# A change to a kernel

A Trainium2 kernel in raw Bass. Each change is traced through the code before it is run; then its result is given, and at the end why.

## The inputs

From the reference program:

~~~python
D_MODEL = 1024
BATCH = 1
SEQ = 256
DEPTH = 2
HEAD_DIM = 64
D_MIX = D_MODEL
RWKV_HEADS = (3 * D_MIX) // (8 * HEAD_DIM)
D_RWKV = RWKV_HEADS * HEAD_DIM
ATTN_HEADS = (3 * D_MIX) // (8 * HEAD_DIM)
D_ATTN = ATTN_HEADS * HEAD_DIM
D_CONV = D_MIX - D_RWKV - D_ATTN
DECAY_LORA = 32
ICLR_LORA = 32
GATE_LORA = 64
CONV_WIDTH = 31
DILATED_PATTERNS = ((128, 1), (512, 4), (2048, 16))
ATTN_BLOCK = 128
D_FF = 2816
NORM_EPS = 1e-6
RWKV_GN_EPS = 64e-5
CONV_LN_EPS = 1e-5
D_SHIFT = 3 * D_RWKV + DECAY_LORA + ICLR_LORA + GATE_LORA
D_IN = D_SHIFT + 3 * D_ATTN + 2 * D_CONV
DEPTH_2 = 1
D_MIX_2 = D_MODEL
ATTN_WIDTH = D_MIX_2 // 2
CONV_WIDTH_2 = D_MIX_2 // 4
POOL_WIDTH = D_MIX_2 - ATTN_WIDTH - CONV_WIDTH_2
N_ATTN_HEADS = ATTN_WIDTH // HEAD_DIM
POOL_WINDOWS = (2, 4, 8, 16)
N_POOL_GROUPS = len(POOL_WINDOWS)
POOL_GROUP = POOL_WIDTH // N_POOL_GROUPS
CONV_K = 3
MOBA_BLOCK = 256
MOBA_TOP_K = 3
NUM_BUCKETS = 32
MAX_DISTANCE = 1024
LN_EPS = 1e-5
NEG_INF = -1e30
def setup_inputs(seed=0):
    out = dict(first_inputs(seed))
    for name, value in second_inputs(seed + 1).items():
        if name != "x":
            out[name + "_2"] = value
    return out
def setup_inputs(seed=0):
    import zlib
    import numpy as np
    out = dict(_drawn_inputs(seed))
    spreads = {}
    factors = {'rwkv_w2': 4.036,
     'rwkv_k_k': 3.358,
     'rwkv_ln_b': 7.518,
     'attn_q_norm': 5.203,
     'attn_k_norm': 5.025,
     'conv_dw_b': 3.351,
     'conv_ln_b': 7.426,
     'ln1_g_2': 2.835}
    for name, (base, spread) in spreads.items():
        noise = np.random.default_rng([zlib.crc32(name.encode()), seed]).standard_normal(out[name].shape)
        drawn = base * np.exp(spread * noise) if base else spread * noise
        out[name] = __import__('jax').numpy.asarray(drawn.astype(out[name].dtype))
    for name, factor in factors.items():
        out[name] = (out[name] * factor).astype(out[name].dtype)
    return out
~~~

## The kernel

This version passes the check below. Parts that the changes do not touch are left out, as marked.

~~~python
from contextlib import ExitStack
import numpy as np
import concourse.bass as bass
from concourse import mybir
F32 = mybir.dt.float32
F32R = mybir.dt.float32r
ALU = mybir.AluOpType
ACT = mybir.ActivationFunctionType
AX = mybir.AxisListType.X
P = 128
SEQ, D, DEPTH = 256, 1024, 2
NT = SEQ // P
# ... lines 13 to 19 left out
NH1, NH2 = 6, 8
# ... lines 21 to 33 left out
assert GROUPS == 11 and NCH == 23 and DEPTH == 2
R, K, V, LORA, AQ, AK, AV, CU, CG = 0, 3, 6, 9, 10, 13, 16, 19, 21
# ... lines 36 to 40 left out
    rows, at = {}, 0
# ... lines 42 to 50 left out
def constants():
# ... lines 52 to 59 left out
    parts = {
# ... lines 61 to 70 left out
        "scan": np.broadcast_to(f(np.arange(SEQ) % CHUNK != 0), (P, SEQ)),
# ... lines 72 to 79 left out
    parts["poolw"] = np.concatenate(
        [np.concatenate([np.broadcast_to(1.0 / np.minimum(pos, w), (64, SEQ)) for w in pair], 0)
         for pair in ((2, 4), (8, 16))], 1)
    at, cols = 0, {}
# ... lines 84 to 92 left out
    hot = np.zeros((33, 384), np.float32)
    hot[bucket, np.arange(384)] = (d >= 0)
    hot[32] = np.where(d < 0, NEG, 0.0)
    heads = f(np.arange(12 * 64)[None, :] // 64 == np.arange(12)[:, None])
    return packed, cols, hot, heads
# ... lines 98 to 122 left out
SIGNALS = {
    "gain_picked": 1, "gain_psum": 1, "gain_ready": 1, "rows_picked": 1, "params_psum": 1, "params_ready": 1,
    "mu_ready": 1, "half_done": 9, "squares_done": 12, "half_mean": 6, "rms_root": 6, "normed": 6, "turned": 12,
    "h_high": 48, "h_low": 48, "prod_done": 22, "ff_high": 22, "mix_high": 4, "mix_low": 4, "gu_mm": 44,
    "low_copied": 88, "summed": 88, "silu_done": 22, "ff_ready": 22, "x_updated": 12, "proj_ready": 0,
# ... lines 128 to 130 left out
    "bonus_mm": 1, "bonus_ready": 1, "qk_sq": 1, "qk_sum": 1, "qk_root": 1, "qk_inv": 1, "k_rows": 1, "k_spread": 1,
    "k_ready": 1, "tok_mm": 10, "tok_copied": 8, "v_centred": 2, "a_mm": 2, "d_ready": 2, "mats_mm": 6,
    "mats_ready": 6, "dt_ready": 3, "inv_seed": 1, "copy_mm": 27, "add_mm": 15, "copy_done": 27, "add_done": 15,
    "pav_mm": 2, "pav_done": 2, "mat_mm": 2, "mat_done": 2, "sa_mm": 4, "sa_done": 4, "st_mm": 3, "st_done": 3,
    "cend_ready": 3, "y_mm": 2, "y_sq": 2, "y_gated": 2, "gn_var": 2, "gn_root": 2, "gn_rows": 2, "gn_spread": 2,
    "mixr_ready": 2, "score_mm": 6, "biased": 6, "maxed": 6, "exp_done": 12, "p_ready": 6, "pt_mm": 6, "pt_done": 6,
    "av_mm": 6, "mixa_ready": 3, "conv_sig": 1, "conv_acc": 1, "cl_mean": 1, "cl_sq": 1, "cl_var": 1, "cl_root": 1,
    "cl_ready": 1, "mixc_ready": 2, "pool_ready": 0, "pool_mm": 0, "taps_act": 0, "taps_picked": 0, "lag_done": 0,
    "taps_done": 0, "stats_ready": 0,
}
def build(nc, a, out):
    packed_cols = constants()[1]
    ctx = ExitStack()
    with ctx:
        def sb(name, shape):
            return ctx.enter_context(nc.sbuf_tensor(name, shape, F32))
        loaded = {n: ctx.enter_context(nc.semaphore(f"loaded_{n}")) for n in SLOTS}
        high = {n: ctx.enter_context(nc.semaphore(f"high_{n}")) for n in SLOTS}
        split = {n: ctx.enter_context(nc.semaphore(f"split_{n}")) for n in SLOTS}
        used = {n: ctx.enter_context(nc.semaphore(f"used_{n}")) for n in KINDS}
        ident_in = ctx.enter_context(nc.semaphore("ident_in"))
        consts_in = ctx.enter_context(nc.semaphore("consts_in"))
        x_in = ctx.enter_context(nc.semaphore("x_in"))
        rows_in = ctx.enter_context(nc.semaphore("rows_in"))
        wpool_in = ctx.enter_context(nc.semaphore("wpool_in"))
        second_in = ctx.enter_context(nc.semaphore("second_in"))
        tab_in = ctx.enter_context(nc.semaphore("tab_in"))
        tab_ones = ctx.enter_context(nc.semaphore("tab_ones"))
        tab_psum = ctx.enter_context(nc.semaphore("tab_psum"))
        tab_turned = ctx.enter_context(nc.semaphore("tab_turned"))
        biasrow_mm = ctx.enter_context(nc.semaphore("biasrow_mm"))
        spread_ready = ctx.enter_context(nc.semaphore("spread_ready"))
        gain_in = ctx.enter_context(nc.semaphore("gain_in"))
        setup_done = ctx.enter_context(nc.semaphore("setup_done"))
        spread_out = ctx.enter_context(nc.semaphore("spread_out"))
        bias_in = ctx.enter_context(nc.semaphore("bias_in"))
        lora_in = ctx.enter_context(nc.semaphore("lora_in"))
        slot_free = ctx.enter_context(nc.semaphore("slot_free"))
        stored = ctx.enter_context(nc.semaphore("stored"))
        names = """gain_picked gain_psum gain_ready rows_picked params_psum params_ready mu_ready half_done squares_done
            half_mean rms_root normed turned h_high h_low prod_done ff_high mix_high mix_low gu_mm low_copied summed
            silu_done ff_ready x_updated proj_ready dve_link pool_link scaled shifted copied lora_acts lora_mm decay_sig
            iclr_sig gate_copied cum_ready exps_done kk_sq kk_sum kk_root kk_inv kk_rows kk_spread kk_ready rw_ready bonus_sq
            bonus_mm bonus_ready qk_sq qk_sum qk_root qk_inv k_rows k_spread k_ready tok_mm tok_copied v_centred
            a_mm d_ready mats_mm mats_ready dt_ready inv_seed copy_mm add_mm copy_done add_done
# ... lines 176 to 179 left out
        S = {n: ctx.enter_context(nc.semaphore(n)) for n in names}
        past = dict.fromkeys(names, 0)
# ... lines 182 to 188 left out
        cst = sb("cst", [P, list(packed_cols.values())[-1][1]])
        rows = sb("rows", [P, DEPTH, P])
# ... lines 191 to 194 left out
        hot = sb("hot", [33, 384])
# ... lines 196 to 198 left out
        hpair = ctx.enter_context(nc.sbuf_tensor("hT", [P, 2, KC, SEQ], F32R))
# ... lines 200 to 203 left out
        staged = {n: [over_work(f"{n}_{part}", 4096 * i + 2048 * j, 2048) for j, part in enumerate(("hi", "lo"))]
                  for i, n in enumerate(KINDS)}
        ffT = [over_work(f"ff_{part}", 12288 + 1024 * j, 2, 512) for j, part in enumerate(("hi", "lo"))]
        psum = [ctx.enter_context(nc.psum_tensor(f"bank{i}", [P, 512], F32)) for i in range(8)]
# ... lines 208 to 217 left out
        def const(name, parts=slice(0, P)):
            lo, hi = packed_cols[name]
            return cst[parts, lo:hi]
# ... lines 221 to 277 left out
        bias2, o = area(12288, NH2, 2 * P)
        spread = hot[0:NH2, :]
        rows2, o = area(o_ffn + 3072, 2, P)
        tab, o = area(o, 64)
        assert o <= o_ffn + 3584
        wpool, o = area(20184, 2, P)
        assert o <= WORK
        avtok2, o = area(4096, NT, 512)
        logit2, o = area(o, 2, 384)
        probT2, o = area(o, 2, 384)
        cz, o = area(o, 2, SEQ)
        pl, o = area(o, 2, 2, SEQ)
        assert o <= 8192
        rstd = small[:, 0:8]
        eps = {n: small[:, 8 + i:9 + i] for i, n in enumerate(("norm", "gn", "ln", "kk"))}
        amax, anmax, asum, arec = (small[:, 12 + 16 * i:28 + 16 * i].rearrange("p (h t) -> p h t", t=NT)
                                   for i in range(4))
        unused = small[:, 92:93]
        halfsum = small[:, 74:76]
        lnbias = small[:, 93:95]
        lnstat = small[:, 76:88].rearrange("p (a b) -> p a b", a=2)
# ... lines 299 to 308 stand in the diff
        class Chain:
            def __init__(self, eng, sem):
                self.eng, self.sem, self.n = eng, sem, 0
            def __call__(self, ins):
                self.n += 1
                ins.then_inc(self.sem, 1)
                self.eng.wait_ge(self.sem, self.n)
        class Uses:
            def __init__(self, layer):
                self.layer = layer
                self.base = lambda n: sum(FILLS[m][n] for m in range(layer))
                self.n = dict.fromkeys(SLOTS + KINDS, 0)
            def now(self, name, more=0):
                return self.base(name) + (more + self.n[name] + 1)
            def ffn(self, kind):
                for n in SLOTS:
                    self.n[n] += 6 if n.endswith("0") else 5
                for n in KINDS:
                    self.n[n] += ffn_fills(kind)[n]
            def tiles(self):
# ... lines 329 to 340 left out
        for layer in range(DEPTH):
            count = {n: 2 * (6 if n.endswith("0") else 5) for n in SLOTS}
            count |= {n: sum(ffn_fills(last_kind(layer, f))[n] for f in range(2)) for n in KINDS}
# ... lines 344 to 347 left out
        def act_high(act, uses, sl, more=0, more_kind=0, kind=None, cols=2048):
# ... lines 349 to 352 left out
        def dve_low(dve, uses, sl, more=0, kind=None, cols=2048):
# ... lines 354 to 357 left out
        def tile_ready(pe, uses, sl, more=0):
            pe.wait_ge(split[sl], uses.now(sl, more) + 1)
        def products_done(eng, uses, kind, more=0):
# ... lines 361 to 366 left out
        def fill(sp, uses, name, src, more=0):
            n = uses.now(name, more)
            sp.wait_ge(split[name], n)
            sp.sem_inc(slot_free, 1)
            width = src.shape[2]
            dst = slot[name][:, 0:src.shape[1] * width].rearrange("p (c n) -> p c n", n=width)
            sp.dma_start(dst, src).then_inc(loaded[name], 16)
# ... lines 374 to 377 left out
        def sp_ffn(sp, uses, l, wg, g0, wu, u0, wd, last="gate"):
            def gu(g, par_, more=0):
                fill(sp, uses, f"gate{par_}", columns(wg, l, g * 256 + g0), more)
                fill(sp, uses, f"up{par_}", columns(wu, l, g * 256 + u0), more)
            def dn(g, par_, more=0):
                fill(sp, uses, f"down{par_}", krows(wd, l, g * 256), more)
# ... lines 384 to 386 left out
            with sp.Fori(0, LOOPS) as it:
# ... lines 388 to 395 left out
        def sp_proj(sp, uses, l, w, per, starts):
            with sp.Fori(0, 2) as it:
                for j in range(per):
                    fill(sp, uses, PROJ_SLOTS[j], columns(w, l, starts(it, j) * P), it)
            uses.each(PROJ_SLOTS[:per], 2)
        def sp_mix(sp, uses, l, w):
            for n in range(TILES):
                fill(sp, uses, TILE_SLOTS[n], columns(w, l, STARTS[n] * P, P if n == LAST else 256), slots_before(n))
            uses.tiles()
        def sp_out(sp, uses, l, w, slots, pairs_):
            for sl, pair in zip(slots, pairs_):
                fill(sp, uses, sl, krows(w, l, pair * 256))
# ... lines 408 to 411 left out
        def over_groups(eng, body):
            body(0, 0, 0)
            body(1, 1, 0)
            with eng.Fori(0, LOOPS) as it:
                body(it * 2 + 2, 0, it + 1)
                body(it * 2 + 3, 1, it + 1)
            body(10, 0, LOOPS + 1)
        def later(g):
            return not isinstance(g, int) or g >= 2
        def first_group(g, b):
            return isinstance(g, int) and g + b + past["summed"] == 0
        def final(g):
            return isinstance(g, int) and g == GROUPS - 1
        def pe_ffn(pe, uses, f, n_norm, last="gate", gained=True, halves=True):
            b = f * GROUPS
            def wide(g, par_, more=0):
                for q, name in enumerate(("gate", "up")):
                    tile_ready(pe, uses, f"{name}{par_}", more)
                    w = [t_[:, :].rearrange("p (c n) -> p c n", n=256) for t_ in staged[name]]
# ... lines 431 to 436 stand in the diff
                                h_ready(pe, n_norm, c, gained)
                            at = slice(j * P, (j + 1) * P)
                            pe.matmul(bank[:, :], w[0][:, c, at], hpair[:, :, c, :], start=c == 0, stop=False)
                            mm = pe.matmul(bank[:, 0:SEQ], w[1][:, c, at], hT[0][:, c, :], start=False,
                                           stop=c == KC - 1)
                        if j == 0:
                            mm.then_inc(S["gu_mm"], 1)
                    mm.then_inc(used[name], 1)
            def gu(g, par_, more=0):
                if halves:
                    return wide(g, par_, more)
                if later(g):
                    pe.wait_ge(S["ff_ready"], g + (b - 1) + past["ff_ready"])
                for name, bank in (("gate", psum[par_]), ("up", psum[2 + par_])):
                    tile_ready(pe, uses, f"{name}{par_}", more)
                    w = [t_[:, :].rearrange("p (c n) -> p c n", n=256) for t_ in staged[name]]
                    for j in range(2):
                        for c in range(KC):
                            if isinstance(g, int) and g == 0 and name == "gate" and j == 0:
# ... lines 456 to 459 left out
            def down(g, par_, more=0, first=False, final_=False):
# ... lines 461 to 464 left out
                def part(j, t, h):
                    at = slice(j * SEQ + t * P, j * SEQ + (t + 1) * P)
# ... lines 467 to 469 left out
                if final_:
                    for t, h in HALVES:
                        part(0, t, h)
                        mm = part(1, t, h)
                        if (t, h) != HALVES[-1]:
                            mm.then_inc(S["half_done"], 1)
                else:
                    for j in range(2):
                        for t, h in HALVES:
                            mm = part(j, t, h)
# ... lines 480 to 492 left out
        def act_ahead(act, uses, slots=("gate0", "up0")):
            for sl in slots:
                act_high(act, uses, sl)
        def dve_ahead(dve, uses, slots=("gate0", "up0")):
            for sl in slots:
                dve_low(dve, uses, sl)
        def act_ffn(act, uses, f, last):
# ... lines 500 to 502 left out
                    act.wait_ge(S["gu_mm"], g * 2 + (2 * b + q + 1) + past["gu_mm"])
                else:
                    products_done(act, uses, ("gate", "up")[q], g)
                if not first_group(g, b):
                    act.wait_ge(S["summed"], g * 4 + (4 * b + 2 * q + j - 3) + past["summed"])
                act.activation(low[:, q, j * SEQ:(j + 1) * SEQ], psum[2 * q + j][:, SEQ:], ACT.Copy)\
                   .then_inc(S["low_copied"], 1)
            def group(g, par_, more):
                low_half(g, 0, 0)
                low_half(g, 0, 1)
                if not final(g):
                    act_high(act, uses, f"gate{1 - par_}", more + par_, g + 1)
                low_half(g, 1, 0)
                low_half(g, 1, 1)
                act.wait_ge(S["summed"], g * 4 + (4 * b + 2) + past["summed"])
                if later(g):
                    act.wait_ge(S["ff_ready"], g + (b - 1) + past["ff_ready"])
                act.activation(silu[:, par_, :], whole[:, 0, :], ACT.Silu).then_inc(S["silu_done"], 1)
                if not final(g):
                    act_high(act, uses, f"up{1 - par_}", more + par_, g + 1)
# ... lines 523 to 528 stand in the diff
            if later(g) or g + b + past["ff_ready"]:
                dve.wait_ge(S["ff_ready"], g + b + past["ff_ready"])
            dve.tensor_tensor(prod, silu[:, par_, :], up, ALU.mult).then_inc(S["prod_done"], 1)
            dve.wait_ge(S["prod_done"], g + (b + 1) + past["prod_done"])
            if later(g):
                products_done(dve, uses, "down", g - 2)
            dve.tensor_copy(ffT[0][:, par_, :], prod).then_inc(S["ff_high"], 1)
            dve.wait_ge(S["ff_high"], g + (b + 1) + past["ff_high"])
            dve.tensor_tensor(ffT[1][:, par_, :], prod, ffT[0][:, par_, :].bitcast(F32),
                              ALU.subtract).then_inc(S["ff_ready"], 1)
        def dve_ffn(dve, uses, f, last):
            b = f * GROUPS
            def sum_half(g, q, j):
                dve.wait_ge(S["low_copied"], g * 4 + (4 * b + 2 * q + j + 1) + past["low_copied"])
                at = slice(j * SEQ, (j + 1) * SEQ)
                dve.tensor_tensor(whole[:, q, at], psum[2 * q + j][:, 0:SEQ], low[:, q, at], ALU.add)\
                   .then_inc(S["summed"], 1)
            def group(g, par_, more):
                if not first_group(g, b):
                    dve.wait_ge(S["silu_done"], g + b + past["silu_done"])
                sum_half(g, 0, 0)
                sum_half(g, 0, 1)
                if not final(g):
                    dve_low(dve, uses, f"gate{1 - par_}", more + par_)
                sum_half(g, 1, 0)
                sum_half(g, 1, 1)
                dve.wait_ge(S["summed"], g * 4 + (4 * b + 4) + past["summed"])
                dve.wait_ge(S["silu_done"], g + (b + 1) + past["silu_done"])
                dve_hidden(dve, whole[:, 1, :], par_, g, b, uses)
                if not final(g):
                    dve_low(dve, uses, f"up{1 - par_}", more + par_)
                dve_low(dve, uses, f"down{par_}", more, last if final(g) else "down")
            over_groups(dve, group)
            uses.ffn(last)
        def dve_residual(dve, uses, scale, kind, n, halves=HALVES):
            for t, h in halves:
                if (t, h) != HALVES[-1]:
                    dve.wait_ge(S["half_done"], 3 * n + 2 * t + h + 1 + past["half_done"])
                else:
                    products_done(dve, uses, kind, -1)
                xs = x[:, t, h * 512:(h + 1) * 512]
                dve.scalar_tensor_tensor(xs, psum[4 + 2 * t + h][:, :], scale, xs, ALU.mult, ALU.add)\
# ... lines 571 to 580 stand in the diff
                act.wait_ge(S["squares_done"], 4 * n + 2 * t + h + 1 + past["squares_done"])
                if h == 0:
                    act.activation(halfsum[:, t:t + 1], rstd[:, 2 * t:2 * t + 1], ACT.Identity, bias=eps["norm"],
                                   scale=1.0 / D).then_inc(S["half_mean"], 1)
                else:
                    act.wait_ge(S["half_mean"], NT * n + t + 1 + past["half_mean"])
                    act.activation(rstd[:, 4 + t:5 + t], rstd[:, 2 * t + 1:2 * t + 2], ACT.Sqrt,
                                   bias=halfsum[:, t:t + 1], scale=1.0 / D).then_inc(S["rms_root"], 1)
        def dve_norm(dve, n, t, link):
            dve.wait_ge(S["rms_root"], NT * n + t + 1 + past["rms_root"])
            link(dve.reciprocal(rstd[:, 6 + t:7 + t], rstd[:, 4 + t:5 + t]))
            dve.tensor_scalar(hN[:, t, :], x[:, t, :], rstd[:, 6 + t:7 + t], None, ALU.mult)\
               .then_inc(S["normed"], 1)
        def pe_turn(pe, n, src, ready, count=None):
            for t in range(NT):
                if ready == "x_updated":
                    pe.wait_ge(S["x_updated"], 4 * (n - 1) + 2 * t + 2 + past["x_updated"])
                else:
                    pe.wait_ge(S[ready], NT * (n if count is None else count) + t + 1 + past[ready])
                for c in range(KC):
# ... lines 601 to 625 left out
        def pe_proj(pe, uses, per, n_norm, gained=True):
# ... lines 627 to 662 left out
        def pe_out(pe, uses, k, ready, slots, pairs_, steps=range(2)):
# ... lines 664 to 667 left out
            def part(j, t, h):
# ... lines 669 to 672 left out
            if k == 3:
                for t, h in HALVES:
                    part(0, t, h)
                    mm = part(1, t, h)
                    if (t, h) != HALVES[-1]:
                        mm.then_inc(S["half_done"], 1)
            else:
                for j in steps:
                    for t, h in HALVES:
                        mm = part(j, t, h)
# ... lines 683 to 689 left out
        def half(h):
            return slice(64 * (h % 2), 64 * (h % 2) + 64)
# ... lines 692 to 771 left out
        def chunk(k):
            return slice(CHUNK * k, CHUNK * (k + 1))
        def head(h):
            return slice(64 * h, 64 * h + 64)
        def bank_pair(c):
            return c // 2, slice((c % 2) * SEQ, (c % 2 + 1) * SEQ)
        def three(first):
            return [(psum[first][:, :].rearrange("p (a b) -> p a b", a=2), slice(0, 2)),
                    (psum[first + 1][:, 0:SEQ].rearrange("p (a b) -> p a b", a=1), slice(2, 3))]
# ... lines 781 to 801 left out
        def over_heads(inv, n):
            return inv.unsqueeze(2).broadcast_to([P, n, 64])
        def by_head(rows_):
            return rows_.rearrange("p c (a n) -> p (c a) n", a=2)
        def tokens(t):
            return slice(t * P, (t + 1) * P)
        def by_chunk(t, c):
            return slice(t * 192 + c * CHUNK, t * 192 + (c + 1) * CHUNK)
        def parity(a_):
            return a_.rearrange("p c (t k n) -> p k t c n", t=NT, k=2)
        def pe_tile(pe, uses, n, n_norm, parts=(0, 1)):
# ... lines 813 to 829 left out
        def pe_mix(pe, uses, n_norm, l):
# ... lines 831 to 836 left out
            def turn(i):
                w, t, bank = TURNS[i]
                for c in range(3):
                    if w == 0:
                        src = ar[:, c, t, 0, :]
                    elif w in (1, 2):
# ... lines 843 to 857 left out
            pe.wait_ge(consts_in, 16)
# ... lines 859 to 890 left out
            def mats_of(g):
                for pair in range(2):
                    for side in range(2):
                        for p in (4 * g + 2 * pair, 4 * g + 2 * pair + 1):
# ... lines 895 to 897 left out
                            at = slice(256 * pair + 128 * side, 256 * pair + 128 * (side + 1))
                            for k in range(2):
                                rows_ = slice(t * P + CHUNK * k, t * P + CHUNK * (k + 1))
# ... lines 901 to 998 left out
            for ch in range(4):
# ... lines 1000 to 1007 left out
                if ch > 0:
                    pe.wait_ge(S["mat_done"], (1 if ch == 1 else 2) + past["mat_done"])
                    pe.wait_ge(S["st_done"], ch + past["st_done"])
                    for pr in range(3):
                        at = slice(pr * P, (pr + 1) * P)
# ... lines 1013 to 1015 left out
                if ch < 3:
                    bank = psum[6 + ch % 2]
                    for pr in range(3):
                        at = slice(pr * P, (pr + 1) * P)
# ... lines 1020 to 1022 left out
                    for pr in range(3):
                        at = slice(pr * P, (pr + 1) * P)
# ... lines 1025 to 1041 left out
            def out_unit(k, i):
# ... lines 1043 to 1051 left out
                elif k == 3 and j == 1:
# ... lines 1053 to 1094 left out
        def act_mix(act, uses):
# ... lines 1096 to 1172 left out
            attention = ActAttention(act, logit, probT, BANKS1, 3)
            attention.exps(0)
            copy(11)
            uses.tiles()
            for i in range(4, 10):
                turned(i)
            attention.exps(1)
            for i, (step, b) in enumerate(GROUPS_OF_CHAIN):
                for _, _, kind, n, dst, *_ in (x for x in CHAIN if x[0:2] == (step, b)):
                    if kind == "copy":
                        act.wait_ge(S["copy_mm"], n + 1 + past["copy_mm"])
                        act.activation(chain[dst][:, 4 * b:4 * b + 4, :],
                                       psum[COPY_BANKS[n % 2]][:, 0:SEQ].rearrange("p (a b) -> p a b", a=4), ACT.Copy)\
                           .then_inc(S["copy_done"], 1)
                h = i // 4
                if i % 4 == 2:
                    attention.copy(h)
                if i % 4 == 0 and h:
                    if h + 1 < NH1:
# ... lines 1192 to 1200 stand in the diff
                act.activation(pav[:, t, :], psum[t][:, 0:384], ACT.Copy).then_inc(S["pav_done"], 1)
            for i, k in enumerate((1, 0)):
                act.wait_ge(S["mat_mm"], i + 1 + past["mat_mm"])
                act.activation(mat_[:, k, :], psum[2 + k][:, 0:384], ACT.Copy).then_inc(S["mat_done"], 1)
            for ch in range(4):
                t, rows_ = ch // 2, chunk(ch % 2)
                act.wait_ge(S["sa_mm"], ch + 1 + past["sa_mm"])
                act.activation(satok[rows_, t, :], psum[4 + t][rows_, 0:384], ACT.Copy).then_inc(S["sa_done"], 1)
                if ch == 0:
                    act_high(act, uses, OUT_SLOTS[0])
                if ch == 1:
                    act.wait_ge(S["mixa_ready"], 3 + past["mixa_ready"])
                    act_mixed(act, 3, 6)
                    act.activation(unused, eps["gn"], ACT.Sqrt)
            for k in range(2):
                act.wait_ge(S["y_mm"], k + 1 + past["y_mm"])
                act.activation(ysq[:, k, :].rearrange("p (c t n) -> p t c n", c=3, t=NT),
                               psum[k][:, 0:384].rearrange("p (t c n) -> p t c n", t=NT, c=3), ACT.Square)\
                   .then_inc(S["y_sq"], 1)
# ... lines 1220 to 1239 left out
        def dve_mix(dve, uses, link):
# ... lines 1241 to 1261 left out
            dve.wait_ge(consts_in, 16)
# ... lines 1263 to 1316 left out
            m4 = const("mask4").unsqueeze(1).broadcast_to([P, 2, 4 * CHUNK])
            blk = const("blk16").unsqueeze(1).broadcast_to([P, 4, CHUNK])
            attention = DveAttention(dve, lambda h: bias1[:, h * 256:(h + 1) * 256],
                                     lambda h, t: qkst[:, 6 * t + h:6 * t + h + 1], logit, BANKS1, link)
            def below(side):
                dve.wait_ge(S["a_mm"], side + 1 + past["a_mm"])
                for name, mask in (("D", "low16"), ("L32", "low32"), ("L64", "low64")):
                    ins = dve.tensor_tensor(chain[name][:, side::2, :],
                                            psum[6 + side][:, 0:384].rearrange("p (a b) -> p a b", a=6),
                                            const(mask).unsqueeze(1).broadcast_to([P, 6, CHUNK]), mult)
# ... lines 1327 to 1341 left out
            for t in range(NT):
# ... lines 1343 to 1347 left out
                dve.tensor_tensor(tok[3][:, t, :].rearrange("p (h n) -> p h n", h=NH1), heads_,
                                  mean.unsqueeze(2).broadcast_to([P, NH1, 64]), add).then_inc(S["v_centred"], 1)
# ... lines 1350 to 1359 left out
            dve.tensor_tensor(chain["INV"], chain["DT"], const("eye64").unsqueeze(1).broadcast_to([P, 12, CHUNK]), add)\
# ... lines 1361 to 1363 left out
            for i, (step, b) in enumerate(GROUPS_OF_CHAIN):
# ... lines 1365 to 1379 left out
                if i in (19, 20, 21):
# ... lines 1381 to 1383 left out
                    end = ec[:, :, (c + 1) * CHUNK - 1:(c + 1) * CHUNK].broadcast_to([P, 3, P])
                    dve.tensor_tensor(cend[:, c], end, pairs.unsqueeze(1).broadcast_to([P, 3, P]), mult)\
# ... lines 1386 to 1435 left out
        def pool_mixer(pool, link):
# ... lines 1437 to 1440 left out
            part, acc = proj[:, CG:CG + 2, 1:], mix[:, 6:8, :]
            def per_channel(name, i, n):
                at = ROWS[name] + 2 * i
                return par[:, at:at + 2].unsqueeze(2).broadcast_to([P, 2, n])
            link(pool.tensor_tensor(part, z, per_channel("conv_dw_w", CONV_W - 1, SEQ), mult))
            link(pool.tensor_tensor(acc, part, per_channel("conv_dw_b", 0, SEQ), add))
            for lag in range(1, CONV_W):
                n = SEQ - lag
                link(pool.tensor_tensor(part[:, :, lag:], z[:, :, 0:n], per_channel("conv_dw_w", CONV_W - 1 - lag, n),
                                        mult))
                ins = pool.tensor_tensor(acc[:, :, lag:], acc[:, :, lag:], part[:, :, lag:], add)
# ... lines 1452 to 1457 left out
        def dve_gain_turned(dve):
            dve.wait_ge(S["gain_psum"], 1 + past["gain_psum"])
            dve.tensor_copy(par[:, 0:8], psum[3][:, 0:8]).then_inc(S["gain_ready"], 1)
            dve.wait_ge(S["gain_ready"], 1 + past["gain_ready"])
# ... lines 1462 to 1480 left out
        N_ROW_DMAS = len(ROW_SOURCES) - 1 + DEPTH + 4
        def load_rows(eng):
            n = 0
            for at, src in ROW_SOURCES:
                if src is None:
                    for l in range(DEPTH):
# ... lines 1487 to 1503 left out
        SECOND = DEPTH
# ... lines 1505 to 1517 left out
        def load_ln(eng, g, b):
            for i, n in enumerate((g, b)):
                eng.dma_start(ln_gb[:, i, :], a[n].broadcast_to([P, D])).then_inc(x_in, 16)
        def pe_second(pe, uses):
# ... lines 1522 to 1526 left out
            pe_turn(pe, 0, x, "x_updated")
# ... lines 1528 to 1542 left out
            for h in range(NH2):
                if h + 2 < NH2:
# ... lines 1545 to 1551 left out
            attention.value(NH2 - 1)
# ... lines 1553 to 1562 left out
        def act_second(act, uses):
# ... lines 1564 to 1585 left out
            for h in range(NH2):
                if h + 1 < NH2:
# ... lines 1588 to 1592 left out
            attention.out_(NH2 // 2 - 1)
# ... lines 1594 to 1608 left out
            def group(g, par_, more):
# ... lines 1610 to 1616 left out
                for q, bank in enumerate((psum[2 + par_], psum[par_])):
                    for j in range(2):
                        at = slice(j * SEQ, (j + 1) * SEQ)
# ... lines 1620 to 1637 left out
            act.activation(unused, eps["ln"], ACT.Sqrt)
            for t in range(NT):
                act.wait_ge(S["stats_ready"], NT * n + t + 1 + past["stats_ready"])
                act.activation(rstd[:, t:t + 1], lnvar[:, t, 1:2], ACT.Sqrt, bias=eps["ln"])\
                   .then_inc(S["rms_root"], 1)
        def dve_ln(dve, uses, kind, n, link):
            def residual(t):
                for h in range(2):
                    if (t, h) != HALVES[-1]:
                        dve.wait_ge(S["half_done"], 3 * n + 2 * t + h + 1 + past["half_done"])
                    else:
                        products_done(dve, uses, kind, -1)
                    xs = x[:, t, h * 512:(h + 1) * 512]
                    ins = dve.scalar_tensor_tensor(xs, xs, ALPHA, psum[4 + 2 * t + h][:, :], ALU.mult, ALU.add)
                link(ins)
            def stats(t):
                for h in range(2):
                    ins = dve.bn_stats(lnstat[:, h, :], x[:, t, h * 512:(h + 1) * 512])
                link(ins)
                dve.bn_aggr(lnvar[:, t, :], lnstat).then_inc(S["stats_ready"], 1)
# ... lines 1658 to 1664 stand in the diff
                dve.wait_ge(S["rms_root"], NT * n + t + 1 + past["rms_root"])
                link(dve.reciprocal(rstd[:, 4 + t:5 + t], rstd[:, t:t + 1]))
                dve.scalar_tensor_tensor(x[:, t, :], x[:, t, :], rstd[:, 4 + t:5 + t], ln_gb[:, 1, :],
                                         ALU.mult, ALU.add).then_inc(S["normed"], 1)
            residual(0)
            stats(0)
            centred(0)
            residual(1)
            scaled(0)
            stats(1)
            centred(1)
            scaled(1)
        def dve_second(dve, uses, link):
            dve_ahead(dve, uses, PROJ_SLOTS[:1])
            dve_residual(dve, uses, 0.5, last_kind(DEPTH - 1, 1), -1)
            dve.wait_ge(S["params_psum"], 1 + past["params_psum"])
            dve.tensor_copy(par2[:, 0:2, :].rearrange("p a b -> p (a b)"), psum[0][:, 0:88])
            dve.tensor_copy(par2[:, 2:4, :].rearrange("p a b -> p (a b)"), psum[0][:, 128:216])
            dve.tensor_copy(par2c, psum[0][:, 216:224]).then_inc(S["params_ready"], 1)
            dve_turned(dve, 0, None)
# ... lines 1685 to 1690 left out
            for h in range(NH2):
                if h + 1 < NH2:
# ... lines 1693 to 1740 left out
        def pool_second(pool, link):
            mult, add = ALU.mult, ALU.add
            pool.wait_ge(S["x_updated"], past["x_updated"])
# ... lines 1744 to 1750 left out
            part = proj[:, CC2:CC2 + 2, 1:]
            for lag in (1, 2):
                for c in range(2):
                    i = 2 * (2 - lag) + c
                    ins = pool.tensor_scalar(part[:, c, lag:], cz[:, c, 0:SEQ - lag], par2c[:, i:i + 1], None, mult)
                link(ins)
                link(pool.tensor_tensor(mix[:, 4:6, lag:], mix[:, 4:6, lag:], part[:, :, lag:], add))
            pool.tensor_tensor(mix[:, 4:6, :], mix[:, 4:6, :], proj[:, CB2:CB2 + 2, 1:], mult)\
                .then_inc(S["mixc_ready"], 1)
            p_ = proj[:, PI2:PI2 + 2, 1:]
            u, v = pl[:, 0], pl[:, 1]
            link(pool.tensor_copy(u, p_))
            link(pool.tensor_tensor(u[:, :, 1:], u[:, :, 1:], p_[:, :, 0:SEQ - 1], add))
            link(pool.tensor_copy(v, u))
            link(pool.tensor_tensor(v[64:P, 0, 2:], v[64:P, 0, 2:], u[64:P, 0, 0:SEQ - 2], add))
            link(pool.tensor_tensor(v[:, 1, 2:], v[:, 1, 2:], u[:, 1, 0:SEQ - 2], add))
            link(pool.tensor_copy(u, v))
            link(pool.tensor_tensor(u[:, 1, 4:], u[:, 1, 4:], v[:, 1, 0:SEQ - 4], add))
            link(pool.tensor_copy(v, u))
            link(pool.tensor_tensor(v[64:P, 1, 8:], v[64:P, 1, 8:], u[64:P, 1, 0:SEQ - 8], add))
            link(pool.tensor_tensor(v, v, const("poolw").rearrange("p (a b) -> p a b", a=2), mult))
# ... lines 1772 to 1778 stand in the diff
                sp_ffn(sp, uses, l, a["ffn1_w_gate"], 0, a["ffn1_w_up"], 0, a["ffn1_w_down"])
                load_loras(sp, l)
                sp_mix(sp, uses, l, a["w_in"])
                sp_out(sp, uses, l, a["w_out"], OUT_SLOTS, OUT_PAIRS)
                sp_ffn(sp, uses, l, a["ffn2_w_gate"], 0, a["ffn2_w_up"], 0, a["ffn2_w_down"], last_kind(l, 1))
# ... lines 1784 to 1790 stand in the diff
            sp_ffn(sp, uses, 0, a["w_up_2"], DFF, a["w_up_2"], 0, a["w_down_2"])
        @block.gpsimd
        def _(pool):
            for n, v in (("norm", NORM_EPS), ("gn", GN_EPS), ("ln", LN_EPS), ("kk", 1e-12)):
                pool.memset(eps[n], v)
            pool.memset(proj[:, :, 0:1], 0.0).then_inc(setup_done, 1)
            pool.wait_ge(setup_done, 1)
            pool.memset(tab[32:33, 0:NH2], 1.0).then_inc(tab_ones, 1)
            load_rows(pool)
            link = Chain(pool, S["pool_link"])
            for l in range(DEPTH):
                layer_begins(l)
                pool.wait_ge(S["params_ready"], 1 + past["params_ready"])
                pool_mixer(pool, link)
            layer_begins(SECOND)
            pool_second(pool, link)
        @block.scalar
        def _(act):
            act.dma_start(cst[:, 0:P], a["consts"][:, 0:P]).then_inc(ident_in, 16)
# ... lines 1810 to 1816 stand in the diff
                uses = Uses(l)
                if l:
                    act_ahead(act, uses, ("gate0",))
# ... lines 1820 to 1825 stand in the diff
                act_ffn(act, uses, 0, "gate")
                act_ahead(act, uses, PROJ_SLOTS[:1])
                act_norm(act, 1)
                act.wait_ge(S["params_ready"], 1 + past["params_ready"])
                act_turned(act, 1, "norm_mix")
                act_ahead(act, uses, PROJ_SLOTS[1:2])
                act_mix(act, uses)
                if l == DEPTH - 1:
                    act_second_loads(act)
                act_ahead(act, uses, ("gate0",))
                act_norm(act, 2)
                act_turned(act, 2, "norm_ffn2")
                act_ahead(act, uses, ("up0",))
                act_ffn(act, uses, 1, last_kind(l, 1))
            layer_begins(SECOND)
            act_second(act, Uses(SECOND))
        @block.vector
        def _(dve):
            for n in SLOTS:
                dve.sem_inc(split[n], 1)
            dve.wait_ge(setup_done, 1)
# ... lines 1847 to 1854 stand in the diff
                uses = Uses(l)
                dve_pick_gain(dve, l)
                if l:
                    dve_ahead(dve, uses, ("gate0",))
                    dve_residual(dve, uses, 0.5, last_kind(l - 1, 1), -1, HALVES[:3])
                dve_norm(dve, 0, 0, link)
                if l:
                    dve_residual(dve, uses, 0.5, last_kind(l - 1, 1), -1, HALVES[3:])
                dve_gain_turned(dve)
                dve_norm(dve, 0, 1, link)
# ... lines 1865 to 1870 stand in the diff
                dve_ahead(dve, uses, PROJ_SLOTS[:1])
                dve_residual(dve, uses, 0.5, "gate", 0, HALVES[:3])
                dve_norm(dve, 1, 0, link)
                dve_residual(dve, uses, 0.5, "gate", 0, HALVES[3:])
                dve_rows_turned(dve)
                dve_norm(dve, 1, 1, link)
                dve_turned(dve, 1, "norm_mix")
                dve_ahead(dve, uses, PROJ_SLOTS[1:2])
                dve_mix(dve, uses, link)
                dve_ahead(dve, uses, ("gate0",))
                dve_residual(dve, uses, 1.0, "down", 1, HALVES[:3])
                dve_norm(dve, 2, 0, link)
                dve_residual(dve, uses, 1.0, "down", 1, HALVES[3:])
                dve_norm(dve, 2, 1, link)
                dve_turned(dve, 2, "norm_ffn2")
                dve_ahead(dve, uses, ("up0",))
                dve_ffn(dve, uses, 1, last_kind(l, 1))
            layer_begins(SECOND)
            dve_second(dve, Uses(SECOND), link)
        @block.tensor
        def _(pe):
            for n in KINDS:
                pe.sem_inc(used[n], 1)
# ... lines 1894 to 1902 stand in the diff
                pe.wait_ge(S["gain_picked"], 1 + past["gain_picked"])
                if l:
# ... lines 1905 to 1910 stand in the diff
                  .then_inc(S["params_psum"], 1)
                pe_turn(pe, 1, hN, "normed")
                pe_mix(pe, uses, 1, l)
                pe_turn(pe, 2, hN, "normed")
                pe_ffn(pe, uses, 1, 2, last_kind(l, 1))
            layer_begins(SECOND)
            pe_second(pe, Uses(SECOND))
INS = ["x", "norm_ffn1", "ffn1_w_gate", "ffn1_w_up", "ffn1_w_down", "norm_mix", "w_in", "shift_mu", "rwkv_w0",
       "rwkv_w2", "rwkv_a0", "rwkv_a2", "rwkv_g2", "rwkv_k_k", "rwkv_k_a", "rwkv_r_k", "rwkv_ln_w", "rwkv_ln_b",
       "attn_q_norm", "attn_k_norm", "conv_dw_w", "conv_dw_b", "conv_ln_w", "conv_ln_b", "w_out", "norm_ffn2",
       "ffn2_w_gate", "ffn2_w_up", "ffn2_w_down", "w_in_2", "conv_w_2", "w_pool_2", "pool_scale_2", "w_out_2",
       "ln1_g_2", "ln1_b_2", "w_up_2", "ffn_conv_w_2", "ffn_conv_b_2", "w_down_2", "ln2_g_2", "ln2_b_2",
       "rel_bias_2"]
def kernel(**inputs):
    import concourse.bacc as bacc
    from concourse.bass_utils import run_bass_kernel_spmd
    nc = bacc.Bacc("TRN2", target_bir_lowering=False, num_devices=1)
    packed, _, hot, heads = constants()
    arrays = {f"in_{n}_dram": np.ascontiguousarray(inputs[n]) for n in INS}
    arrays["in_consts_dram"] = packed
    arrays["in_hot_dram"] = hot
    arrays["in_heads_dram"] = heads
    args = {n: nc.dram_tensor(f"in_{n}_dram", arrays[f"in_{n}_dram"].shape, F32, kind="ExternalInput").ap()
            for n in INS + ["consts", "hot", "heads"]}
# ... lines 1935 to 1938 left out
~~~

## The check

Each version is built for the chip and then run in the instruction-level simulator with its race detector on. The run must end, and the outputs must be finite and agree with the reference within bounds. A version can fail by a data race, a semaphore race, a deadlock, NaN or inf, wrong values, a read of memory that it has not written, or a refusal by the build. The simulator fills memory that was never written with NaN and refuses most reads of bytes that still belong to an earlier tile.

## Change 1, to the kernel above

~~~diff
--- before.py
+++ after.py
@@ -299,10 +299,12 @@
         lnvar = small[:, 88:92].rearrange("p (a b) -> p a b", a=2)
         block = ctx.enter_context(nc.Block())
         scratch = nc.dram_tensor("bias_scratch", [P, NH2, 384], F32)
-        def act_bias_out(act):
-            act.wait_ge(spread_ready, 1)
-            act.dma_start(scratch.ap().rearrange("p h x -> h p x"), spread.unsqueeze(1).broadcast_to([NH2, P, 384]))\
-               .then_inc(spread_out, 16)
+        def act_bias_out(act, part):
+            if part == 0:
+                act.wait_ge(spread_ready, 1)
+            at = slice(4 * part, 4 * part + 4)
+            act.dma_start(scratch.ap().rearrange("p h x -> h p x")[at],
+                          spread[at].unsqueeze(1).broadcast_to([4, P, 384])).then_inc(spread_out, 16)
         def col(name, i=0):
             c = ROWS[name] + i
             return par[:, c:c + 1]
@@ -431,6 +433,8 @@
                     for j in range(2):
                         if not first_group(g, b):
                             pe.wait_ge(S["summed"], g * 4 + (4 * b + 2 * q + j - 3) + past["summed"])
+                        elif (q, j) == (1, 1):
+                            pe.wait_ge(spread_ready, 1)
                         bank = psum[2 * q + j]
                         for c in range(KC):
                             if isinstance(g, int) and g == 0 and name == "gate" and j == 0:
@@ -523,6 +527,8 @@
                     act_high(act, uses, f"down{par_}", more, g)
                 else:
                     act_high(act, uses, f"down{par_}", more, g + 1, last)
+                if (uses.layer, f) == (DEPTH - 1, 1) and isinstance(g, int) and g < 2:
+                    act_bias_out(act, g)
             over_groups(act, group)
             uses.ffn(last)
         def dve_hidden(dve, up, par_, g, b, uses):
@@ -571,10 +577,10 @@
                    .then_inc(S["x_updated"], 1)
         def act_norm(act, n):
             act.activation(unused, eps["norm"], ACT.Sqrt)
-            if n + past["x_updated"] == 0:
-                act.wait_ge(x_in, 16)
             for t, h in HALVES:
-                if n + past["x_updated"]:
+                if n + past["x_updated"] == 0:
+                    act.wait_ge(x_in, 16 * (t + 1))
+                else:
                     act.wait_ge(S["x_updated"], 4 * (n - 1) + 2 * t + h + 1 + past["x_updated"])
                 act.activation(hN[:, t, h * 512:(h + 1) * 512], x[:, t, h * 512:(h + 1) * 512], ACT.Square,
                                accum_out=rstd[:, 2 * t + h:2 * t + h + 1]).then_inc(S["squares_done"], 1)
@@ -1192,9 +1198,6 @@
                         attention.exps(h + 1)
                     if h % 2 == 0:
                         attention.out_(h // 2 - 1)
-                if i == 12:
-                    if uses.layer == DEPTH - 1:
-                        act_bias_out(act)
             attention.out_(2)
             for t in range(NT):
                 act.wait_ge(S["pav_mm"], t + 1 + past["pav_mm"])
@@ -1658,7 +1661,7 @@
                 dve.wait_ge(S["stats_ready"], NT * n + t + 1 + past["stats_ready"])
             def centred(t):
                 if t == 0:
-                    dve.wait_ge(x_in, 16 * (1 + 2 * n + 2))
+                    dve.wait_ge(x_in, 16 * (NT + 2 * n + 2))
                 link(dve.scalar_tensor_tensor(x[:, t, :], x[:, t, :], lnvar[:, t, 0:1], ln_gb[:, 0, :],
                                               ALU.subtract, ALU.mult))
             def scaled(t):
@@ -1772,7 +1775,8 @@
             pool.tensor_tensor(u, v, p_, ALU.subtract).then_inc(S["pool_ready"], 1)
         @block.sync
         def _(sp):
-            sp.dma_start(x[:, :, :], a["x"][0].rearrange("(t p) n -> p t n", p=P)).then_inc(x_in, 16)
+            for t in range(NT):
+                sp.dma_start(x[:, t, :], a["x"][0, t * P:(t + 1) * P, :]).then_inc(x_in, 16)
             for l in range(DEPTH):
                 layer_begins(l)
                 uses = Uses(l)
@@ -1784,7 +1788,7 @@
             layer_begins(SECOND)
             uses = Uses(SECOND)
             sp_proj(sp, uses, 0, a["w_in_2"], 5, start2)
-            sp.wait_ge(spread_out, 16)
+            sp.wait_ge(spread_out, 32)
             pitch = NH2 * 384
             sp.dma_start(bias2, bass.AP(scratch, P - 1, [[pitch - 1, P], [384, NH2], [1, 2 * P]])).then_inc(bias_in, 16)
             sp_out(sp, uses, 0, a["w_out_2"], OUT2_SLOTS, OUT2_PAIRS)
@@ -1810,7 +1814,6 @@
             act.dma_start(rows[0:8, :, :], a["norm_ffn1"].rearrange("l (r p) -> r l p", p=P)).then_inc(gain_in, 16)
             act.dma_start(tab[0:NH2, 32:64], a["rel_bias_2"]).then_inc(tab_in, 16)
             act.dma_start(hot[:, :], a["hot"]).then_inc(tab_in, 16)
-            act.dma_start(cst[:, P:], a["consts"][:, P:]).then_inc(consts_in, 16)
             act.wait_ge(setup_done, 1)
             for l in range(DEPTH):
                 layer_begins(l)
@@ -1820,6 +1823,7 @@
                 act_norm(act, 0)
                 if l == 0:
                     act_ahead(act, uses, ("gate0",))
+                    act.dma_start(cst[:, P:], a["consts"][:, P:]).then_inc(consts_in, 16)
                 act.wait_ge(S["gain_ready"], 1 + past["gain_ready"])
                 act_turned(act, 0, "norm_ffn1")
                 act_ahead(act, uses, ("up0",))
@@ -1847,8 +1851,6 @@
             dve.wait_ge(gain_in, 16)
             dve.wait_ge(tab_psum, 1)
             dve.tensor_copy(tab[0:32, 0:NH2], psum[0][0:32, 256:256 + NH2]).then_inc(tab_turned, 1)
-            dve.wait_ge(biasrow_mm, 1)
-            dve.tensor_copy(spread, psum[1][0:NH2, 0:384]).then_inc(spread_ready, 1)
             link = Chain(dve, S["dve_link"])
             for l in range(DEPTH):
                 layer_begins(l)
@@ -1865,6 +1867,9 @@
                 if l == 0:
                     dve_ahead(dve, uses, ("gate0",))
                 dve_turned(dve, 0, "norm_ffn1")
+                if l == 0:
+                    dve.wait_ge(biasrow_mm, 1)
+                    dve.tensor_copy(spread, psum[3][0:NH2, 0:384]).then_inc(spread_ready, 1)
                 dve_ahead(dve, uses, ("up0",))
                 dve_ffn(dve, uses, 0, "gate")
                 dve_pick_rows(dve, l)
@@ -1894,9 +1899,6 @@
             pe.wait_ge(ident_in, 16)
             pe.wait_ge(tab_in, 32)
             pe.transpose(psum[0][0:32, 256:256 + NH2], tab[0:NH2, 32:64], ident[0:NH2, 0:NH2]).then_inc(tab_psum, 1)
-            pe.wait_ge(tab_turned, 1)
-            pe.wait_ge(tab_ones, 1)
-            pe.matmul(psum[1][0:NH2, 0:384], tab[0:33, 0:NH2], hot[:, :], start=True, stop=True).then_inc(biasrow_mm, 1)
             for l in range(DEPTH):
                 layer_begins(l)
                 uses = Uses(l)
@@ -1905,6 +1907,12 @@
                     pe.wait_ge(S["summed"], past["summed"])
                 pe.transpose(psum[3][:, 0:8], row_now[0:8, :], ident[0:8, 0:8]).then_inc(S["gain_psum"], 1)
                 pe_turn(pe, 0, hN, "normed")
+                if l == 0:
+                    pe.wait_ge(tab_turned, 1)
+                    pe.wait_ge(tab_ones, 1)
+                    pe.wait_ge(S["gain_ready"], 1)
+                    pe.matmul(psum[3][0:NH2, 0:384], tab[0:33, 0:NH2], hot[:, :], start=True, stop=True)\
+                      .then_inc(biasrow_mm, 1)
                 pe_ffn(pe, uses, 0, 0)
                 pe.wait_ge(S["rows_picked"], 1 + past["rows_picked"])
                 pe.transpose(psum[3][:, 0:NROWS], row_now[0:NROWS, :], ident[0:NROWS, 0:NROWS])\
~~~

### Trace

1. Hunks in order.
 - `act_bias_out` takes `part`, storing heads 4·part to 4·part+3 of `spread` to `scratch`, +16 on `spread_out` each.
 - `wide` gains a PE wait on `spread_ready` before bank 3 in the first group.
 - `act_ffn` calls `act_bias_out(act, g)` for g = 0, 1 in the last layer's f = 1.
 - `act_norm` waits `x_in` at 16·(t+1) per half.
 - `act_mix` drops its `act_bias_out` call.
 - `centred` waits 16·(NT+2n+2).
 - SP loads x as two DMAs, each +16 on `x_in`.
 - SP waits `spread_out` at 32.
 - The ACT load of `cst[:, P:]` moves after the first norm.
 - The DVE copy to `spread` moves after `dve_turned`, reading bank 3 instead of bank 1.
 - The PE bias matmul moves after `pe_turn` into bank 3, with a `gain_ready` wait.

2. `act_bias_out` shapes. `spread = hot[0:NH2, :]` is [8, 384]; `spread[at]` is [4, 384], broadcast to [4, 128, 384]. The rearranged `scratch` slice at heads 0:4 or 4:8 is [4, 128, 384]. Shapes match and the two destinations are disjoint heads. Starting at partition 4 concerns only a DMA; no compute engine takes that operand.

3. Does part 1 miss its wait? Part 0 executes `act.wait_ge(spread_ready, 1)` on ACT before its DMA, and g = 1 follows on the same sequencer. The value never falls in the printed lines, so part 1 is covered.

4. How often is it called? `over_groups` runs `body(0, 0, 0)`, `body(1, 1, 0)`, then loop bodies whose g is an expression, then `body(10, ...)`. The test `isinstance(g, int) and g < 2` selects exactly g = 0 and 1. With DEPTH = 2 and `(uses.layer, f) == (1, 1)`, there are two calls, so `spread_out` ends at 32. SP waits 32 before reading `scratch`: both DMAs share a semaphore, but only their full sum is awaited.

5. Is `hot` overwritten too soon? The matmul reads `hot[:, :]` and signals `biasrow_mm`; DVE waits for that before writing `spread`. ACT's store comes a layer later behind `spread_ready`. Later writes to `hot` do not appear in the printed lines.

6. Bank 3 around the moved matmul. The PE transpose writes `psum[3][:, 0:8]` with `gain_psum`; DVE copies it out with `gain_ready`. PE now waits `gain_ready` at 1 before writing `psum[3][0:NH2, 0:384]`. DVE then reads after `biasrow_mm`. Next, `wide` at g = 0 writes `psum[2 * q + j]`; bank 3 is (q, j) = (1, 1), where the new `elif` waits `spread_ready`. For layer 0, `first_group` is true only when g + b + past is 0, namely g = 0, f = 0. At g = 1 the `summed` branch takes over. Bank 3 is closed on these accesses; the banks of `pe_turn` are left out.

7. Can the new waits form a cycle? PE before the matmul needs `tab_turned` (DVE prologue), `tab_ones` (Pool prologue) and `gain_ready` (DVE, after `gain_psum` which PE has already issued). DVE then needs `biasrow_mm`, which depends on nothing later in DVE. PE reaches (1, 1) after gate groups and the first `up` group; `tile_ready` for `up0` needs DVE's `dve_ahead(dve, uses, ("up0",))`, which sits after the spread copy. The copy needs only the earlier matmul. No cycle appears. The bank 1 use is gone, along with its DVE read.

8. Moved constants DMA. `ident` comes from `cst[:, 0:P]`, still loaded first under `ident_in`. The mixer waits `consts_in` on PE and DVE at 16. The DMA is issued after ACT's norm instructions, which do not depend on it. Readers in omitted lines are undecided here.

9. Now x. SP issues `x[:, 0, :]` then `x[:, 1, :]` back to back, with no wait between, each `.then_inc(x_in, 16)`. ACT in layer 0 with n = 0 waits `x_in >= 16` for (0,0) and (0,1), then 32 for (1,0) and (1,1). Is 16 proof that the t = 0 half landed? The semaphore counts +1 from each of up to 16 engines. With 128 partitions on each side, each copy uses 16 engines. One engine may finish its share of both DMAs while another has not finished the first: for example fifteen posts from DMA 0 and one from DMA 1 make 16 with one engine's partitions of `x[:, 0, :]` still missing.

10. Could issuing on the one SP queue rescue it? The Trainium skill's page on DMA bandwidth and descriptors says completion is not FIFO per issuing engine, and describes this very case: with two DMAs in flight on one semaphore, a wait for 16·(k+1) can pass before DMA k has landed, which showed stale partitions on trn2. No other wait precedes the read: `act.activation(hN[:, t, ...], x[:, t, ...], ACT.Square, ...)` follows directly. In the old version the single x DMA made 16 unambiguous.

11. Does the DVE reader add an ordering? `dve_norm(dve, 0, 0, link)` waits `rms_root`, derived from those same ACT instructions, and then `link` on DVE's own reciprocal, so it inherits the ambiguity. The 32 wait for t = 1 is sound, being the sum of both DMAs.

12. Count of the later wait: x contributes 32, `load_ln` adds 32 per call. For n = 0 `centred` now waits 16·4 = 64; formerly 48 with one x DMA. The sum is consistent, assuming `load_ln` calls are placed as before.

13. Ranking. The bias relocation, its counts and bank 3 close on the printed lines. The `x_in >= 16` wait can be met by a mixture of increments from two unordered DMAs, at the very start of the run. It is a semaphore race first; the unordered read of `x[:, 0, :]` is its consequence. The forecast is that the race detector refuses this wait, with some chance that it instead treats the queue as ordered.

Verdict before the run: it fails with a semaphore race (chance of passing: 22 in 100).

### Result

The version failed with a semaphore race.

~~~text
SemaphoreRace: Activation (I-1026) waits for semaphore $123 x_in >= 16, which can be met by SP (I-61) (incremented it to 16) and also by SP (I-62) (incremented it to 32): on hardware the wait may pass after either.
~~~

## Trying a fix

Step 9 found this: I-1026 is the first-half x_in >= 16 wait, I-61 and I-62 the two x loads, counting to 16 and 32. A completion wait between those loads orders the second's increments after the counted ones, with all totals kept and no semaphore added.

~~~diff
--- before.py
+++ after.py
@@ -1777,4 +1777,6 @@
         def _(sp):
             for t in range(NT):
+                if t:
+                    sp.wait_ge(x_in, 16 * t)
                 sp.dma_start(x[:, t, :], a["x"][0, t * P:(t + 1) * P, :]).then_inc(x_in, 16)
             for l in range(DEPTH):
~~~

SP issues the second load only after the first has posted all 16, so ACT's wait for 16 covers x[:, 0, :] alone. The new wait needs only the load before it and cannot close a cycle. The totals 32 and 64 stay. The remaining risk is a hidden fault in the moved bias matmul, the banks of pe_turn or early readers of the moved constants, all resting on left-out lines. Chance of passing: 83 in 100.

The patched version passed the check.

The run confirms that the wait for 16 is now unambiguous. The patched version was not run on a chip. The patch cures the fault but adds more order than needed: SP issues the second load of x, and every fill behind it, only after the first has landed, so the overlap of the two loads is given up. A semaphore per half would keep it. No other printed wait shows the slip.

## Why change 1 failed

The rule comes from the Trainium skill's DMA page: the engines of a DMA finish independently, and two DMAs in flight on one semaphore can fill a lower count with increments of the later one. Before the change, one DMA of x made 16 unambiguous.

A run on a chip could give wrong values: the Square of `x[:, 0, :]` could read partitions not yet landed. The page reports stale partitions on trn2 for this pattern; this kernel was not run on a chip.

The trace in hindsight. The forecast was right. Steps 9 and 10 decided it, and the example of fifteen increments plus one holds, with k = 16 for 128 partitions.

Step 12's arithmetic recounts: 32 + 32 = 64 for n = 0, against 48 before the change, and 64 stays in the patched version. It assumed where `load_ln` is called, which is left out.

Step 10's "No other wait precedes the read" is too wide: `act.wait_ge(setup_done, 1)` stands earlier on ACT, though it waits for a Pool memset and does not order the load of x.

Steps 6 and 8 left the banks of `pe_turn` and some `consts_in` readers open because those lines are left out. The patched version passed with the moved bias matmul, the two scratch stores and the later constants load unchanged, which settles those doubts for the simulator only.

To carry over. When one DMA is split into several that share a semaphore, check every wait below the new total: if the DMAs can be in flight together, a partial count does not say which one landed, even from one issuing queue.
